# A change to a kernel

A Trainium2 kernel in raw Bass. Each change is traced through the code before it is run; then its result is given, and at the end why.

## The inputs

From the reference program:

~~~python
D_MODEL = 2048
BATCH = 1
SEQ = 512
DEPTH = 1
CHUNK = 64
HEAD_DIM = 128
SWA_Q_HEADS = 8
SWA_KV_HEADS = 2
SWA_GROUP = SWA_Q_HEADS // SWA_KV_HEADS
WINDOW = 128
WINDOW_CHUNKS = WINDOW // CHUNK
FOX_HEADS = 8
Q_BLOCK = 128
ROPE_THETA = 10000.0
D_FF = ((8 * D_MODEL // 3 + 255) // 256) * 256
EPS = 1e-6
NEG_INF = -1e30
SWA_Q_W = SWA_Q_HEADS * HEAD_DIM
SWA_KV_W = SWA_KV_HEADS * HEAD_DIM
FOX_W = FOX_HEADS * HEAD_DIM
IN_WIDTHS = (SWA_Q_W, SWA_KV_W, SWA_KV_W, FOX_W, FOX_W, FOX_W, FOX_HEADS, D_MODEL, D_MODEL)
IN_TOTAL = sum(IN_WIDTHS)
kernel_name = 'hybrid_swa_sink_fox_swiglu_adaln_block'
_drawn_inputs = setup_inputs
def setup_inputs(seed: int = 0) -> dict:
    key = jax.random.key(seed)
    ks = jax.random.split(key, 20)
    L, D = DEPTH, D_MODEL
    def nrm(k, shape, scale):
        return jax.random.normal(k, shape, jnp.float32) * scale
    return {
        'x': nrm(ks[0], (BATCH, SEQ, D), 1.0),
        'c': nrm(ks[1], (BATCH, D), 1.0),
        'w_ada': nrm(ks[2], (L, D, 6 * D), 0.5 * D ** -0.5),
        'b_ada': nrm(ks[3], (L, 6 * D), 0.01),
        'norm1_w': 1.0 + nrm(ks[4], (L, D), 0.02),
        'w_in': nrm(ks[5], (L, D, IN_TOTAL), D ** -0.5),
        'b_forget': 1.0 + nrm(ks[6], (L, FOX_HEADS), 0.5),
        'swa_q_norm_w': 1.0 + nrm(ks[7], (L, HEAD_DIM), 0.02),
        'swa_k_norm_w': 1.0 + nrm(ks[8], (L, HEAD_DIM), 0.02),
        'swa_sinks': nrm(ks[9], (L, SWA_Q_HEADS), 0.5),
        'fox_q_norm_w': 1.0 + nrm(ks[10], (L, HEAD_DIM), 0.02),
        'fox_k_norm_w': 1.0 + nrm(ks[11], (L, HEAD_DIM), 0.02),
        'w_o_swa': nrm(ks[12], (L, SWA_Q_W, D), SWA_Q_W ** -0.5),
        'w_o_fox': nrm(ks[13], (L, FOX_W, D), FOX_W ** -0.5),
        'w_out': nrm(ks[14], (L, D, D), D ** -0.5),
        'norm2_w': 1.0 + nrm(ks[15], (L, D), 0.02),
        'w_ffn_in': nrm(ks[16], (L, D, 2 * D_FF), D ** -0.5),
        'w_ffn_out': nrm(ks[17], (L, D_FF, D), D_FF ** -0.5),
    }
def setup_inputs(seed=0):
    import zlib
    import numpy as np
    out = dict(_drawn_inputs(seed))
    spreads = {}
    factors = {'b_ada': 5.848,
     'norm1_w': 8.0,
     'swa_q_norm_w': 8.0,
     'swa_k_norm_w': 8.0,
     'swa_sinks': 8.0,
     'fox_q_norm_w': 8.0,
     'fox_k_norm_w': 8.0,
     'norm2_w': 8.0}
    for name, (base, spread) in spreads.items():
        noise = np.random.default_rng([zlib.crc32(name.encode()), seed]).standard_normal(out[name].shape)
        drawn = base * np.exp(spread * noise) if base else spread * noise
        out[name] = __import__('jax').numpy.asarray(drawn.astype(out[name].dtype))
    for name, factor in factors.items():
        out[name] = (out[name] * factor).astype(out[name].dtype)
    return out
~~~

## The kernel

This version passes the check below. Parts that the changes do not touch are left out, as marked.

~~~python
from contextlib import ExitStack
import numpy as np
import concourse.bass as bass
from concourse import mybir
P = 128
ALU = mybir.AluOpType
ACT = mybir.ActivationFunctionType
F32 = mybir.dt.float32
F32R = mybir.dt.float32r
D = 2048
S = 512
TB = S // P
KD = D // P
# ... lines 14 to 30 left out
IN_TOTAL = G0 + 2 * D
UK = 4
UN = 2 * P
RING = 4
# ... lines 35 to 42 stand in the diff
A_R, A_N, A_I = F_R, 8, HQ
B_R, B_N, B_I = A_R + A_N * A_I, 8, HQ
B_LAST = 4
C_R, C_N, C_I = B_R + B_N * (B_I - 1) + B_LAST, 4, D // UN
D_R, D_N, D_I = C_R + C_N * C_I, 8, D // UN // 2
E_R = D_R + D_N * D_I
STEP = KD // UK
# ... lines 50 to 56 left out
HB = 2 * P
# ... lines 58 to 83 left out
assert sum(CHUNKS) == FG and CHUNKS[0] == CHUNKS[1] == PAIRS
# ... lines 85 to 103 left out
def build_block(nc, x, c, w_ada, b_ada, norm1_w, w_in, b_forget, swa_q_norm_w, swa_k_norm_w,
                swa_sinks, fox_q_norm_w, fox_k_norm_w, w_o_swa, w_o_fox, w_out, norm2_w,
                w_ffn_in, w_ffn_out, consts, out):
    with ExitStack() as ctx:
        def sem(name):
            return ctx.enter_context(nc.semaphore(name))
        T = 4 * S
        arena_base = (nc.sbuf_base + 31) // 32 * 32
        arena_bytes = nc.sbuf_usable_end - arena_base
        def at(name, offset, cols, dt=F32):
            assert offset + 4 * cols <= arena_bytes, (name, offset, cols)
            return nc.alloc_sbuf_tensor_at(name, [P, cols], dt, offset=arena_base + offset)
        H = 0
        STORE = H + 2 * KD * T
        RAW = STORE + 36 * T
# ... lines 119 to 121 left out
        ONES = SMALL + 2400
        FORGET = ONES + 4 * P
        TAB = FORGET + 2 * T
        WORK = TAB + 2 * T
# ... lines 126 to 131 left out
        x_rows = at("x_rows", STORE, TB * D)
        junk = at("junk", H, D)
        xn = at("xn", H + KD * T, KD * S)
        g_raw = [at("g_raw0", STORE + 17 * T, GK * GW), at("g_raw1", STORE + 14 * T, GK * GW)]
        g_hi = [at("g_hi0", STORE + 8 * T, GK * GW, F32R), at("g_hi1", STORE + 2 * T, GK * GW, F32R)]
        g_lo = [at("g_lo0", STORE + 11 * T, GK * GW, F32R), at("g_lo1", STORE + 5 * T, GK * GW, F32R)]
        g_first = [at("g_first_hi", H + 10 * T, GK * GW, F32R), at("g_first_lo", H + 13 * T, GK * GW, F32R)]
        x_raw = at("x_raw", STORE + 20 * T, KD * S)
        rot = at("rot", STORE, 10 * S)
        val = at("val", STORE + 10 * T, 10 * S)
        rot_r = at("rot_r", STORE, 10 * S, F32R)
        val_r = at("val_r", STORE + 10 * T, 10 * S, F32R)
        ones_r = at("ones_r", ONES, P, F32R)
        qf = at("qf", STORE + 20 * T, 8 * S)
        kf = at("kf", STORE + 28 * T, 8 * S)
        of_hi = at("of_hi", STORE + 20 * T, 8 * S, F32R)
        of_lo = at("of_lo", STORE + 28 * T, 8 * S, F32R)
        oa_hi = at("oa_hi", STORE + 2 * T, 8 * S, F32R)
        oa_lo = at("oa_lo", STORE + 12 * T, 8 * S, F32R)
        x2 = at("x2", STORE + 8 * T, KD * S)
        r2 = at("r2", STORE + 35 * T, S)
        mov = at("mov", H, PAIRS * 2 * CW, F32R)
        blocks_of = [at("blocks0", STORE + 24 * T, 8 * HB), at("blocks1", STORE + 28 * T, 8 * HB)]
        ht = at("ht", STORE + 32 * T, 2 * S)
        q12 = [at("q12_0", STORE + 34 * T, 2 * HB, F32R), at("q12_1", FORGET + 9 * T, 2 * HB, F32R)]
        u_stage = at("u_stage", STORE + 28 * T, 2 * CW, F32R)
        y_grp = [at("y_grp0", STORE + 28 * T, 4 * S), at("y_grp1", STORE + 32 * T, 4 * S)]
        out_st = at("out_st", H + 42 * T, 2 * TB * S)
        w_sum = [at("w_sum0", WHI + 14 * T, 4 * HB), at("w_sum1", FORGET + 7 * T, 4 * HB)]
        w_slot = [at("w_slot0", WHI, 2 * CW, F32R), at("w_slot1", WHI + 7 * T, 2 * CW, F32R),
                  at("w_slot2", FORGET, 2 * CW, F32R)]
        xr = at("xr", STORE + 24 * T, 4 * S)
        sq2 = at("sq2", STORE + 28 * T, 2 * S)
        sumsq = at("sumsq", STORE + 30 * T, S)
        small_all = at("small_all", SMALL, (ONES - SMALL) // 4)
        small, o = {}, 0
        for name, cols in (("ident", P), ("ones", P), ("mod", 6 * KD), ("bada", 6 * KD), ("vec", 52),
# ... lines 169 to 175 left out
        ident, ones, mod, bada, vec = (small[n] for n in ("ident", "ones", "mod", "bada", "vec"))
# ... lines 177 to 181 left out
        fq_rows = at("fq_rows", FORGET, S, F32R)
        fk_rows = at("fk_rows", FORGET + T, S, F32R)
        fq_set, fk_set = at("fq_set", FORGET, S), at("fk_set", FORGET + T, S)
        cos = at("cos", TAB, S)
        sin = at("sin", TAB + T, S)
        foxmask = at("foxmask", TAB, S)
# ... lines 188 to 194 stand in the diff
        full = at("full", W4, 4 * S)
        sq = at("sq", W4, 2 * S)
        sq_low = at("sq_low", W4, 2 * S, F32R)
# ... lines 198 to 203 left out
        BW = TAB + T + 8 * P
# ... lines 205 to 212 left out
        fz = at("fz", FORGET, 2 * S)
        bank = [ctx.enter_context(nc.psum_tensor(f"bank{b}", [P, S], F32)) for b in range(8)]
# ... lines 215 to 220 left out
        ada_mac, ada_summed, ada_cols = sem("ada_mac"), sem("ada_summed"), sem("ada_cols")
# ... lines 222 to 227 left out
        weights_ready = sem("weights_ready")
        g_landed = [sem("g_landed0"), sem("g_landed1")]
        x_squared, r_root, r_ready, diag_ready = (
# ... lines 231 to 236 stand in the diff
        tab_landed, vec_zeroed, y_rooted, x_rooted = sem("tab_landed"), sem("vec_zeroed"), sem("y_rooted"), sem("x_rooted")
        sink_set, sumsq_zero = sem("sink_set"), sem("sumsq_zero")
        f_act, f_dve = sem("f_act"), sem("f_dve")
# ... lines 240 to 244 left out
        y0_done, first_evicted, ramp_mod = sem("y0_done"), sem("first_evicted"), sem("ramp_mod")
# ... lines 246 to 290 left out
        after = {id(a): b for a, b in zip((ph_a, ph_b, ph_c), (ph_b, ph_c, ph_d))}
        def ahead(ph, i, j, last):
            j += LEAD
            n = B_LAST if last and ph is ph_b else ph["n"]
# ... lines 295 to 298 left out
            if ph is ph_d:
                return None
            return after[id(ph)], 0, j - n
        def numbers(ph, i, j):
            k = 2 if ph["ada"] is not None else 1
# ... lines 304 to 309 left out
        def sum_squares(dst, hi, low):
            nc.tensor.matmul(dst, lhsT=ones_r[:], rhs=hi, start=True, stop=False)
            return nc.tensor.matmul(dst, lhsT=ones_r[:], rhs=low, start=False, stop=True)
# ... lines 313 to 317 left out
        def y_rotate(eng, y):
# ... lines 319 to 329 left out
            dst = tile(rot, y) if isinstance(y, int) else rot[:, bass.ds((y - 1) * S + S, S)]
            eng.tensor_tensor(dst, hd, tmp, ALU.add).then_inc(y_chain, 1)
        def chunk(c):
            w = RG[c // STEP] * P
            slot = c % R_SLOTS * RING * UK * UN
            return ramp_w[:, slot:slot + 2 * UK * w].rearrange("p (b k n) -> p b k n", b=2, k=UK)
        def macs_to(c):
            p, j = divmod(c, STEP)
            return UK * STEP * RG0[p] + UK * (j + 1) * RG[p]
# ... lines 339 to 342 left out
        def raw_landed_at(v):
            return sum(16 if UNITS[n][0] == 2 else 32 for n in range(v % RING, v + 1, RING))
# ... lines 345 to 357 left out
            return w_sum[(v + 1) % 2]
        def ends(v):
            return UNITS[v][1] if 0 <= v < NV and UNITS[v][2] == UNITS[v][3] - 1 else None
        PLAIN_BANKS = (((0, 5), (1, 6)), ((4, 3), (2, 7)))
# ... lines 362 to 368 stand in the diff
        swa_blocks = [list(range(max(qb - 1, 0), qb + 1)) for qb in range(TB)]
        def starts(blocks):
            n, got = 0, []
            for b in blocks:
# ... lines 373 to 381 left out
        def _(sp):
# ... lines 383 to 385 left out
            def load(u, src, width=UN):
                dst = unit(w_raw, u).rearrange("p (k n) -> p k n", k=UK)
                sp.dma_start(dst[:, :, 0:width], src).then_inc(raw_landed[u % RING], 32)
            def load_pair(u, kq, col0, col1):
                dst = unit(w_raw, u).rearrange("p (k n) -> p k n", k=UK)
                for t, c0 in enumerate((col0, col1)):
                    sp.dma_start(dst[:, :, t * P:(t + 1) * P],
# ... lines 393 to 397 left out
            def summed(a):
                sp.wait_ge(ada_mac, UK * (a + 1))
            def load_first(p):
                k0 = p * GK
                dst = g_raw[p % 2][:].rearrange("p (k n) -> p k n", k=GK)
                for c0, a, b in ((KA0, 0, 4 * P), (G0 + D + (B_I - 1) * UN, 4 * P, GW)):
                    sp.dma_start(dst[:, :, a:b], w_in_k[:, k0:k0 + GK, c0:c0 + b - a]).then_inc(g_landed[p % 2], 16)
            def load_chunk(c):
                p, j = divmod(c, STEP)
                w = RG[p] * P
                for b, c0 in enumerate((D, 0)):
                    sp.dma_start(chunk(c)[:, b], w_ada_k[:, j * UK:(j + 1) * UK, c0 + RG0[p] * P:c0 + RG0[p] * P + w]
                                 ).then_inc(chunk_landed[c % R_SLOTS], 16)
            sp.wait_ge(vec_zeroed, 1)
            for v, r0 in ((c, 0), (norm1_w, KD), (norm2_w, 2 * KD)):
                sp.dma_start(vecrows[r0:r0 + KD, 0:P], v.rearrange("a (r p) -> (a r) p", p=P)).then_inc(vec_landed, 16)
            load_x(0)
# ... lines 415 to 421 stand in the diff
                load_chunk(n)
                if n in first_behind:
                    p = first_behind[n]
                    if p == 1:
                        sp.wait_ge(xn_ready, KD)
# ... lines 427 to 429 left out
            sp.wait_ge(ada_mac, macs_to(STEP * len(RG) - 2))
            with sp.Fori(0, A_I) as i:
                for j in range(A_N):
# ... lines 433 to 437 left out
                    summed(STEP * ADA_A + A_N * i + j - 2)
                    load_ada(A_U + 2 * j + 1, j % STEP, (2 * ADA_A + j // STEP * 2) * P + i * 2 * UN)
            summed(STEP * ADA_C - 1)
# ... lines 441 to 452 left out
            with sp.Fori(0, C_I) as i:
                for j in range(C_N):
# ... lines 455 to 457 left out
                    summed(STEP * ADA_C + C_N * i + j - 2)
                    load_ada(C_U + 2 * j + 1, j, 2 * ADA_C * P + i * UN)
            with sp.Fori(0, D_I) as i:
                for j in range(D_N):
                    split(D_R + D_N * i + j - 2)
                    load(D_U + 2 * j, w_out_k[:, (j % 4) * UK:(j % 4 + 1) * UK, bass.ds((j // 4) * UN + i * 2 * UN, UN)])
                    summed(STEP * ADA_D + D_N * i + j - 2)
                    load_ada(D_U + 2 * j + 1, j % STEP, (2 * ADA_D + j // STEP * 2) * P + i * 2 * UN)
            summed(STEP * (ADA_D + 2 * D_I) - 1)
            split(E_R - 1)
            for v, (part, g, s, steps, p, ch, n) in enumerate(UNITS):
# ... lines 469 to 472 left out
                dst = e_raw_slot(v).rearrange("p (k n) -> p k n", k=2)
                if part < 2:
                    for half, c0 in enumerate((DFF + g * HB, g * HB)):
                        sp.dma_start(dst[:, :, half * HB:(half + 1) * HB],
                                     w_fi_k[:, 2 * p:2 * p + 2, c0:c0 + HB]).then_inc(e_raw[v % RING], 16)
                else:
                    sp.dma_start(dst, w_fo_k[:, 2 * p:2 * p + 2, n * 2 * HB:(n + 1) * 2 * HB]
# ... lines 480 to 490 left out
        def _(pe):
            def gemm(r, slot, hi, lo, k0, banks, first, last, ready=None, reads=None, ks=range(UK)):
# ... lines 493 to 495 left out
                for k in ks:
                    if ready is not None:
                        pe.wait_ge(ready, reads(k0 + k))
                    for t, b in enumerate(banks):
                        cols = slice(k * UN + t * P, k * UN + (t + 1) * P)
                        first_k, last_k = first and k == 0, last and k == UK - 1
                        xh, xl = tile(hi, k0 + k), tile(lo, k0 + k)
                        nc.tensor.matmul(bank[b][:], lhsT=whi[:, cols], rhs=xh, start=first_k, stop=False)
                        nc.tensor.matmul(bank[b][:], lhsT=whi[:, cols], rhs=xl, start=False, stop=False)
                        mm = nc.tensor.matmul(bank[b][:], lhsT=wlo[:, cols], rhs=xh, start=False, stop=last_k)
                if ks[-1] == UK - 1:
                    mm.then_inc(unit_done, 1)
            def cols_of_step(s):
                pe.wait_ge(ada_summed, s + 3)
                pe.wait_ge(col_copied, s + 1)
                for t in range(2):
                    mm = nc.tensor.matmul(bank[4][:, t:t + 1], lhsT=ada_sum[:, t * P:(t + 1) * P],
                                          rhs=ones[:, 0:1], start=True, stop=True)
                mm.then_inc(ada_cols, 1)
# ... lines 515 to 519 left out
            for tb in range(TB):
                pe.wait_ge(x_landed[tb], 16)
                for q in range(4):
                    if tb:
                        pe.wait_ge(xt_copied if q < 2 else xt_dve, 2 * tb + q % 2 - 1)
                    for k in range(4 * q, 4 * q + 4):
                        mm = nc.tensor.transpose(bank[q][:, k % 4 * P:(k % 4 + 1) * P],
                                                 x_rows[:, tb * D + k * P:tb * D + (k + 1) * P], ident[:])
                    mm.then_inc(x_turned, 1)
            def normalised(k):
                if k >= len(NORM_BANKS):
                    pe.wait_ge(xn_copied, k - len(NORM_BANKS) + 1)
                for tb in range(TB):
                    mm = nc.tensor.matmul(bank[NORM_BANKS[k % len(NORM_BANKS)]][:, tb * P:(tb + 1) * P],
                                          lhsT=x_rows[:, tb * D + k * P:tb * D + (k + 1) * P],
                                          rhs=diag[:, tb * P:(tb + 1) * P], start=True, stop=True)
                mm.then_inc(xn_ready, 1)
# ... lines 537 to 551 stand in the diff
                    pe.wait_ge(lo_done, p + 1)
# ... lines 553 to 567 stand in the diff
                        mm.then_inc(y0_done, 1)
                if kk == GK - 1:
                    mm.then_inc(unit_done, 1)
            pe.wait_ge(xt_copied, 2 * TB)
            pe.wait_ge(xt_dve, 2 * TB)
            pe.wait_ge(vecs_copied, 2)
# ... lines 574 to 587 stand in the diff
                else:
                    pe.wait_ge(act_evicted, evicted)
                    pe.wait_ge(first_evicted, 2)
                pe.wait_ge(y_stats, y + 1)
                pe.wait_ge(y_sq_low, y + 1)
                sum_squares(bank[6][:], y_sq_hi(y), tile(sq_low, 0))
                for tb in range(TB):
                    mm = nc.tensor.transpose(bank[7][:, tb * P:(tb + 1) * P],
                                             sq[:, S + tb * P:S + (tb + 1) * P], ident[:])
                mm.then_inc(y_posts, 1)
            y_post(0, None)
            for i in range(A_I):
                for j in range(A_N):
# ... lines 601 to 613 left out
                    if j == (4 if i else 5):
# ... lines 615 to 618 left out
                        for t in range(2):
                            mm = sum_squares(bank[4 + t][:], x_sq_hi(i, t), tile(sq_low, t))
                        mm.then_inc(x_posts, 1)
# ... lines 622 to 624 left out
            def probabilities(where, n):
                pe.wait_ge(p_scaled, n)
                for b, (bk, cb) in enumerate(where):
                    mm = nc.tensor.transpose(bank[bk][:, cb * P:(cb + 1) * P], logits[:, b * P:(b + 1) * P], ident[:])
                mm.then_inc(p_turned, 1)
            def weighted_values(blocks, n):
# ... lines 631 to 634 left out
                for qb, b0 in enumerate(starts(blocks)):
                    for m, kb in enumerate(blocks[qb]):
                        mm = nc.tensor.matmul(bank[4][:, qb * P:(qb + 1) * P], lhsT=v_head[:, kb * P:(kb + 1) * P],
                                              rhs=pt[:, (b0 + m) * P:(b0 + m + 1) * P],
                                              start=m == 0, stop=m == len(blocks[qb]) - 1)
                mm.then_inc(pv_done, 1)
            for h in range(B_I):
                late = 1 if h == 0 else 0
                for j in range(B_N if h < B_I - 1 else B_LAST):
# ... lines 644 to 653 left out
                    if j == late:
# ... lines 655 to 659 left out
                        for qb in range(TB):
# ... lines 661 to 663 left out
                            mm = nc.tensor.matmul(bank[4 + qb][:, 0:n], lhsT=fq_head[:, qb * P:(qb + 1) * P],
                                                  rhs=fk_rows[:, 0:n], start=False, stop=True)
                        mm.then_inc(s_done, 1)
                    if j == 2 + late:
                        probabilities(fox_pt, 2 * h + 1)
                    if j == 3 + late:
                        weighted_values(fox_blocks, 2 * h + 1)
                        pe.wait_ge(q_copied, 2 * h + 2)
                        for qb in range(TB):
                            bk, c0 = swa_at[qb]
                            kb = swa_blocks[qb]
                            mm = nc.tensor.matmul(bank[bk][:, c0:c0 + len(kb) * P],
# ... lines 676 to 678 left out
                        mm.then_inc(s_done, 1)
# ... lines 680 to 718 left out
            for t in range(2):
                pe.wait_ge(x2_squared, KD - 1 + t)
                mm = nc.tensor.matmul(bank[4][:], lhsT=ones[:], rhs=tile(sq2, t), start=False, stop=t == 1)
            mm.then_inc(r2_sum, 1)
# ... lines 723 to 733 left out
            def plain_unit(v, g, s):
# ... lines 735 to 737 left out
                for k in range(2):
                    for part in range(2):
                        for t in range(2):
                            b = bank[PLAIN_BANKS[g][1 - part][t]]
                            cols = slice((2 * k + part) * HB + t * P, (2 * k + part) * HB + (t + 1) * P)
                            wh, wl = slot_hi(v)[:, cols], slot_lo(v)[:, cols]
                            if k == 0:
                                for n, (xh, xl) in enumerate(((q12h, q12l), (blk(mov_hi(s), 1), blk(mov_lo(s), 1)))):
                                    dst = b[:, (lo_tok, hi_tok)[n]]
# ... lines 747 to 752 left out
                            else:
# ... lines 754 to 758 left out
                                mm = nc.tensor.matmul(b[:], lhsT=wl, rhs=later[0], start=False, stop=last,
                                                      skip_group_check=True)
                mm.then_inc(e_unit, 1)
            def turn_block(g, tb, bk):
# ... lines 763 to 767 left out
                for q in range(4):
                    mm = nc.tensor.transpose(bank[bk][:, q * P:(q + 1) * P],
                                             y_grp[n % 2][:, q * S + tb * P:q * S + (tb + 1) * P], ident[:])
                mm.then_inc(o_turned, 1)
            pe.wait_ge(x2_done, KD + 4)
            pe.wait_ge(r2_root, 1)
            for v, (part, g, s, steps, p, ch, n) in enumerate(UNITS):
# ... lines 775 to 786 left out
                for idx, (bk, wb, qb) in enumerate(products):
                    if s == 0:
                        bank_free(idx, g)
                    xh, xl = blk(mov_hi(s), qb), blk(mov_lo(s), qb)
                    for t in range(2):
                        cols = slice(wb * HB + t * P, wb * HB + (t + 1) * P)
                        wh, wl = slot_hi(v)[:, cols], slot_lo(v)[:, cols]
                        dst = bank[bk][:, t * HB:(t + 1) * HB]
                        last = s == steps - 1
                        nc.tensor.matmul(dst, lhsT=wh, rhs=xh, start=s == 0 and t == 0, stop=False,
                                         skip_group_check=True)
                        nc.tensor.matmul(dst, lhsT=wh, rhs=xl, start=False, stop=False, skip_group_check=True)
                        mm = nc.tensor.matmul(dst, lhsT=wl, rhs=xh, start=False, stop=last, skip_group_check=True)
                    if last and idx < BLOCKS - 1:
                        mm.then_inc(prod_done, 1)
                mm.then_inc(e_unit, 1)
# ... lines 803 to 810 left out
        def _(act):
            def split(ph, i, j, last):
                at_ = ahead(ph, i, j, last)
                if at_ is None:
# ... lines 815 to 820 left out
                nc.scalar.activation(view[1], view[0], ACT.Copy).then_inc(hi_done, 1)
            def copy_cols(s):
                act.wait_ge(ada_cols, s + 2)
                act.wait_ge(mod_ready, s + 1)
                nc.scalar.activation(colraw[:], bank[4][:, 0:2], ACT.Copy).then_inc(col_copied, 1)
# ... lines 826 to 832 left out
            for tb in range(TB):
# ... lines 834 to 841 left out
                for q in range(2):
                    act.wait_ge(x_turned, 4 * tb + q + 1)
                    nc.scalar.activation(x_raw[:].rearrange("p (k n) -> p k n", k=KD)[:, 4 * q:4 * q + 4,
                                                                                     tb * P:(tb + 1) * P],
                                         bank[q][:].rearrange("p (k n) -> p k n", k=4), ACT.Copy
                                         ).then_inc(xt_copied, 1)
            def copy_norm(k):
                act.wait_ge(xn_ready, k + 1)
                nc.scalar.activation(tile(xn, k), bank[NORM_BANKS[k % len(NORM_BANKS)]][:], ACT.Copy).then_inc(xn_copied, 1)
            def first_high(p):
# ... lines 852 to 854 left out
                nc.scalar.activation(first_hi(p)[:], g_raw[p % 2][:], ACT.Copy).then_inc(hi_done, 1)
            def h_tile(n, k, t, src, a, b, whole):
                act.wait_ge(h_ready, n + 1)
                nc.scalar.activation(tile(whole, t), src, ACT.Identity, scale=a, bias=b).then_inc(h_full, 1)
                act.wait_ge(h_full, n + 1)
                nc.scalar.activation(tile(h_hi, k), tile(whole, t), ACT.Copy).then_inc(h_hi_done, 1)
# ... lines 861 to 863 left out
            nc.scalar.activation(fl_hi[:], fl_raw[:], ACT.Copy).then_inc(fl_hi_done, 1)
            first_high(0)
            for k in range(KD - 2, KD):
                copy_norm(k)
            for p, (k0, n_k) in enumerate(zip(RG0, RG)):
                if p:
                    first_high(k0 // GK)
                act.wait_ge(ada_cols, 1 + k0 + n_k)
                for half in range(k0, k0 + n_k, GK):
                    if half > k0:
                        first_high(half // GK)
                    for r0, c0 in ((KD, 0), (0, n_k)):
                        for k in range(half, half + GK):
                            n, c = r0 + k, c0 + k - k0
                            mod_op = nc.scalar.activation(mod[:, n:n + 1], bank[4][:, c:c + 1], ACT.Identity,
                                                          bias=bada[:, n:n + 1])
                    mod_op.then_inc(ramp_mod, 1)
                    act.wait_ge(ramp_mod, half // GK + 1)
                    for k in range(half, half + GK):
                        n = KD + k
                        a1_op = nc.scalar.activation(a1[:, k:k + 1], mod[:, n:n + 1], ACT.Identity,
                                                     scale=vec[:, n:n + 1], bias=vec[:, n:n + 1])
                    a1_op.then_inc(scale_ready, 1)
                    act.wait_ge(xn_copied, KD)
                    act.wait_ge(scale_ready, half // GK + 1)
                    if half == 10:
                        act.wait_ge(unit_done, 4)
                    for k in range(half, half + GK):
                        h_tile(k, k, k % 2, tile(xn, k), col(a1, k), col(mod, k), full)
            def y_evict(y, b, done=None):
# ... lines 894 to 896 left out
                nc.scalar.activation(tile(rot, y), bank[b][:], ACT.Identity, scale=wy[:, w:w + 1])
                nc.scalar.activation(tile(sq, 1), bank[b + 1][:], ACT.Copy).then_inc(done or act_evicted, 1)
            def y_roots(y):
                act.wait_ge(y_posts, y + 1)
                nc.scalar.activation(tile(rs, 0), bank[6][:], ACT.Sqrt, bias=eps[:], scale=1.0 / DH).then_inc(y_rooted, 1)
                nc.scalar.activation(tile(val, y), bank[7][:], ACT.Copy).then_inc(y_stats, 1)
# ... lines 903 to 905 left out
            act.wait_ge(ramp_mod, G_N)
# ... lines 907 to 913 left out
            act.wait_ge(unit_done, G_N - 1)
# ... lines 915 to 921 left out
            act.wait_ge(unit_done, G_N)
            act.wait_ge(ada_mac, UK * STEP * ADA0_STEPS)
# ... lines 924 to 933 left out
            nc.scalar.activation(fq_rows[:], fq_set[:], ACT.Copy)
            nc.scalar.activation(fk_rows[:], fk_set[:], ACT.Copy).then_inc(f_dve, 1)
            act.wait_ge(f_dve, 1)
            nc.scalar.activation(fz[0:HQ, S:2 * S], bank[5][0:HQ, :], ACT.Identity, bias=bf[0:HQ, :]
                                 ).then_inc(first_evicted, 1)
            act.wait_ge(gate_early, 16)
            def forget():
                for n, (f, b) in enumerate(((ACT.Exp, 0.0), (ACT.Ln, ones[0:HQ, 0:1]))):
# ... lines 942 to 994 left out
            def high_output(dst, n):
                act.wait_ge(pv_done, n + 2)
                nc.scalar.activation(dst, bank[4][:], ACT.Copy).then_inc(o_hi_done, 1)
            def swa_turned(h):
                act.wait_ge(p_turned, 2 * h + 2)
                nc.scalar.activation(pt[:, 4 * P:7 * P], bank[6][:, 0:3 * P], ACT.Copy).then_inc(pt_act, 1)
            def head_pair(h, last):
                for j in range(B_LAST if last else B_N):
# ... lines 1003 to 1005 left out
                    if j == 3:
                        act.wait_ge(p_turned, 2 * h + 1)
                        nc.scalar.activation(pt[:, 4 * P:7 * P], bank[5][:, 0:3 * P], ACT.Copy)
                        nc.scalar.activation(pt[:, 7 * P:10 * P], bank[6][:, 0:3 * P], ACT.Copy).then_inc(pt_act, 1)
# ... lines 1010 to 1027 left out
            def merge(i, last):
# ... lines 1029 to 1037 left out
                for t in range(2):
                    nc.scalar.activation(tile(h_hi, 2 * i + t), tile(gates, t), ACT.Copy).then_inc(m_hi_done, 1)
            merge(0, False)
            each(act, C_I, merge, 1)
            def high_p(v):
# ... lines 1043 to 1047 left out
                if v < V0:
                    nc.scalar.activation(blk(slot_hi(v), 0, 4), e_raw_slot(v), ACT.Copy).then_inc(hi_p, 1)
                else:
                    nc.scalar.activation(blk(slot_hi(v), 0, 3), blk(e_raw_slot(v), 1, 3), ACT.Copy).then_inc(hi_p, 1)
            def high_s(v):
                act.wait_ge(sums_done, 3 * (v - V0) + 3)
                nc.scalar.activation(blk(slot_hi(v), 3, 4), sums(v)[:], ACT.Copy).then_inc(hi_s, 1)
# ... lines 1055 to 1073 left out
            def h2_block(s):
                if s >= 2:
                    act.wait_ge(t_ready, s - 1)
                for t in range(2):
                    k = 2 * s + t
                    act.wait_ge(h2_scaled, k + 1)
                    dst = blocks_of[s % 2][:].rearrange("p (b n) -> p b n", n=HB)[:, t:4:2, :]
# ... lines 1081 to 1083 left out
            def h2_high(s):
# ... lines 1085 to 1091 left out
                nc.scalar.activation(blk(mov_hi(s), 0, 3), blk(b, 1, 3), ACT.Copy).then_inc(h2_hi, 1)
            def h2_high_t(s):
                act.wait_ge(h2_comb, 3 * s + 3)
                nc.scalar.activation(blk(mov_hi(s), 3, 4), blk(blocks_of[s % 2], 4, 4), ACT.Copy).then_inc(h2_hi_t, 1)
# ... lines 1096 to 1104 left out
            def evict(g):
# ... lines 1106 to 1110 left out
                nc.scalar.activation(blk(b0, 4, 2), bank[0][:], ACT.Copy).then_inc(ev_act, 1)
                act.wait_ge(prod_done, 6 * (g - PG) + 5)
                nc.scalar.activation(blk(b0, 0, 2), bank[4][:], ACT.Copy).then_inc(ev_act, 1)
# ... lines 1114 to 1117 left out
            def u_high(g):
# ... lines 1119 to 1123 left out
                nc.scalar.activation(u_stage[:, 0:CW], blk(b0, 1, 7), ACT.Copy).then_inc(u_hi_done, 1)
            def copy_out(m, bk):
# ... lines 1126 to 1129 left out
                nc.scalar.activation(tile(out_st, (n % 2) * TB + tb), bank[bk][:], ACT.Copy).then_inc(o_copied, 1)
# ... lines 1131 to 1148 left out
            for w in range(V0, NV):
# ... lines 1150 to 1152 left out
                if ends(w) is not None:
                    evict(ends(w))
                g = ends(w - 1)
                if g is not None and PG <= g < FG:
                    silu(g)
                g = ends(w - 3)
                if g is not None and 0 < g < FG:
# ... lines 1160 to 1169 left out
        def _(dve):
            v = nc.vector
            def split(ph, i, j, last):
                at_ = ahead(ph, i, j, last)
                if at_ is None:
# ... lines 1175 to 1181 left out
                if p["ada"] is not None:
                    acc = ada_acc if p is ph_a else ada_acc2
                    mac(p["ada"] + p["n"] // STEP * ii + jj // STEP, jj % STEP, p["u"] + 2 * jj + 1,
                        ii * (2 * p["n"] // RING), acc, jj // STEP % 2, p is not ph_a)
            def mac(s, kq, u, uses, accs, s_set, strict):
                dve.wait_ge(raw_landed[u % RING], (u // RING + uses) * 32 + 32)
                w = unit(w_raw, u)
                for k in range(UK):
                    acc = accs[:, (2 * s_set + k % 2) * UN:(2 * s_set + k % 2 + 1) * UN]
                    wk, ck = w[:, k * UN:(k + 1) * UN], cact[:, kq * UK + k:kq * UK + k + 1]
                    if kq == 0 and k < 2:
                        if k == 0:
                            dve.wait_ge(ada_summed, s + (2 if strict else 1))
                        v.tensor_scalar(acc, wk, ck, None, ALU.mult).then_inc(ada_mac, 1)
                    else:
                        dve.wait_ge(ada_mac, s * STEP * UK + kq * UK + k - 1)
                        v.scalar_tensor_tensor(out=acc, in0=wk, scalar=ck, in1=acc, op0=ALU.mult,
                                               op1=ALU.add).then_inc(ada_mac, 1)
            v.memset(vecrows[:], 0.0).then_inc(vec_zeroed, 1)
            v.memset(eps[:], EPS)
            v.memset(ones[:], 1.0).then_inc(ones_set, 1)
            dve.wait_ge(ones_set, 1)
            v.tensor_copy(ones_r[:], ones[:])
# ... lines 1205 to 1219 left out
            def ramp_mac(p, m):
                c, k = STEP * p + m // UK, m % UK
                if k == 0:
                    dve.wait_ge(chunk_landed[c % R_SLOTS], 32 * (c // R_SLOTS + 1))
# ... lines 1224 to 1231 stand in the diff
                    v.scalar_tensor_tensor(out=acc, in0=wk, scalar=ck, in1=acc, op0=ALU.mult,
                                           op1=ALU.add).then_inc(ada_mac, RG[p])
            def first_low(p):
# ... lines 1235 to 1245 left out
                for tb in range(TB):
                    v.tensor_scalar(diag[:, tb * P:(tb + 1) * P], ident[:], rr[:, tb:tb + 1], None,
                                    ALU.mult).then_inc(diag_ready, 1)
# ... lines 1249 to 1256 stand in the diff
                        diagonals()
                    ramp_mac(p, m)
                    if (p, m) == (1, 0):
                        forget_low()
                    if (p, m) in h_behind:
# ... lines 1262 to 1267 stand in the diff
            def y_low(y):
                dve.wait_ge(y_squared, y + 1)
                v.tensor_tensor(tile(sq_low, 0), tile(sq, 0), y_sq_hi(y).bitcast(F32), ALU.subtract
# ... lines 1271 to 1286 left out
            def forget():
# ... lines 1288 to 1291 left out
                v.tensor_tensor_scan(f0, z, z, 0.0, ALU.add, ALU.min).then_inc(f_dve, 1)
# ... lines 1293 to 1331 left out
            def masked(blocks, where, mask, n, stats, h=None):
                dve.wait_ge(masks_landed, 32)
                if h is not None:
# ... lines 1335 to 1337 left out
                for qb, b0 in enumerate(starts(blocks)):
# ... lines 1339 to 1341 left out
                    v.tensor_tensor_reduce(out=logits[:, b0 * P:b0 * P + w], in0=bank[bk][:, c0:c0 + w],
                                           in1=mask[:, wide - w:wide], scale=1.0, scalar=-3.0e38, op0=ALU.add,
# ... lines 1344 to 1349 left out
            def normalise(blocks, n, h=None):
                dve.wait_ge(p_done, n)
                if h is not None:
                    v.tensor_tensor(rowsum[:], rowsum[:], esink[:], ALU.add).then_inc(sums_added, 1)
# ... lines 1354 to 1360 left out
            def low_output(dst, hi, n):
                dve.wait_ge(o_hi_done, n)
                v.tensor_tensor(dst, bank[4][:], hi.bitcast(F32), ALU.subtract).then_inc(o_ready, 1)
# ... lines 1364 to 1395 left out
            def merge(i, last):
# ... lines 1397 to 1413 left out
                for t in range(2):
                    v.tensor_tensor(tile(gates, t), tile(gates, t), tile(gates, 2 + t), ALU.add).then_inc(m_step, 1)
# ... lines 1416 to 1421 left out
            def residual(i, q):
# ... lines 1423 to 1425 left out
                for t in range(2):
                    v.scalar_tensor_tensor(out=tile(x2, 2 * d + t), in0=bank[(2, 0)[q] + t][:],
                                           scalar=col(mod, 2 * KD + 2 * d + t), in1=tile(xr, 2 * q + t),
                                           op0=ALU.mult, op1=ALU.add).then_inc(x2_done, 1)
# ... lines 1430 to 1507 left out
            def plain_product(g):
                for t in range(2):
                    dve.wait_ge(sg_done, 2 * g + t + 1)
                    dst = b0[:].rearrange("p (b n) -> p b n", n=HB)[:, t:4:2, :]
# ... lines 1512 to 1514 left out
            def evict(g, w, tail=False):
# ... lines 1516 to 1520 left out
                v.tensor_tensor(c11, bank[1][:], c11, ALU.add).then_inc(ev_dve, 1)
# ... lines 1522 to 1525 left out
                v.tensor_tensor(c21, bank[6][:], c12, ALU.add).then_inc(ev_dve, 1)
                dve.wait_ge(ev_act, 2 * (g - PG) + 2)
                v.tensor_tensor(c12, c12, d, ALU.add).then_inc(ev_dve, 1)
                dve.wait_ge(ev_dve, 7 * (g - PG) + 3)
                v.tensor_tensor(d, c21, d, ALU.add).then_inc(ev_dve, 1)
# ... lines 1531 to 1533 left out
                v.tensor_tensor(c21, bank[3][:], c21, ALU.add).then_inc(ev_dve, 1)
# ... lines 1535 to 1541 left out
            def u_product(g):
                dve.wait_ge(ev_dve, 7 * (g - PG) + 6)
                for t in range(2):
                    dve.wait_ge(sg_done, 2 * g + t + 1)
                    dst = blk(b0, 2 - 2 * t, 2)
                    v.tensor_tensor(dst, blk(b0, 4 + 2 * t, 2), dst, ALU.mult).then_inc(u_mul, 1)
# ... lines 1548 to 1551 left out
            def accumulate(g, blocks):
# ... lines 1553 to 1555 left out
                for b in blocks:
# ... lines 1557 to 1560 left out
                    v.scalar_tensor_tensor(out=y, in0=blk(b0, b), scalar=mod[:, m:m + 1], in1=y,
                                           op0=ALU.mult, op1=ALU.add).then_inc(y_acc, 1)
# ... lines 1563 to 1624 left out
        def _(pool):
# ... lines 1626 to 1637 left out
            def add_halves(s, accs, s_set):
                pool.wait_ge(ada_mac, s * (STEP * UK) + STEP * UK)
                pool.wait_ge(ada_cols, s + 1)
                even, odd = (accs[:, (2 * s_set + n) * UN:(2 * s_set + n + 1) * UN] for n in range(2))
                g.tensor_tensor(ada_sum[:], even, odd, ALU.add).then_inc(ada_summed, 1)
            def add_bias(s, ct):
                pool.wait_ge(col_copied, s + 2)
                g.tensor_tensor(col(mod, ct, 2), colraw[:], col(bada, ct, 2), ALU.add).then_inc(mod_ready, 1)
# ... lines 1646 to 1698 left out
            def add_squares(d):
                for t in range(2):
                    pool.wait_ge(x2_squared, 2 * d + t + 1)
                    pool.wait_ge(x2_summed, 2 * d + t + 2)
                    g.tensor_tensor(sumsq[:], sumsq[:], tile(sq2, t), ALU.add).then_inc(x2_summed, 1)
# ... lines 1704 to 1783 left out
~~~

## The check

Each version is built for the chip and then run in the instruction-level simulator with its race detector on. The run must end, and the outputs must be finite and agree with the reference within bounds. A version can fail by a data race, a semaphore race, a deadlock, NaN or inf, wrong values, a read of memory that it has not written, or a refusal by the build. The simulator fills memory that was never written with NaN and refuses most reads of bytes that still belong to an earlier tile.

## Change 1, to the kernel above

~~~diff
--- before.py
+++ after.py
@@ -35,8 +35,8 @@
 LEAD = 3
 GK = 2
 G_N = KD // GK
-RG = (2,) * G_N
-RG0 = tuple(range(0, KD, 2))
+RG = (2, 4, 4, 2, 2, 2)
+RG0 = (0, 2, 6, 10, 12, 14)
 R_SLOTS = 3
 GW = 6 * P
 F_R = G_N
@@ -188,7 +188,11 @@
         swamask = at("swamask", TAB + T, 2 * P)
         ada_acc = at("ada_acc", WORK, 4 * UN)
         ramp_acc = [(at("ramp_even0", TAB, S), at("ramp_odd0", TAB + T, S)),
-                    (at("ramp_even1", FORGET, S), at("ramp_odd1", FORGET + T, S))] * (G_N // 2)
+                    (at("ramp_even1", FORGET, 2 * S), at("ramp_odd1", WORK, 2 * S)),
+                    (at("ramp_even2", TAB, 2 * S), at("ramp_odd2", STORE, 2 * S)),
+                    (at("ramp_even3", WORK, S), at("ramp_odd3", WORK + T, S)),
+                    (at("ramp_even4", FORGET, S), at("ramp_odd4", FORGET + T, S)),
+                    (at("ramp_even5", TAB, S), at("ramp_odd5", TAB + T, S))]
         ada_acc2 = at("ada_acc2", FORGET, 4 * UN)
         ada_sum = at("ada_sum", WORK + 16 * UN, UN)
         W4 = WORK + 20 * UN
@@ -231,6 +235,7 @@
             sem("x_squared"), sem("r_root"), sem("r_ready"), sem("diag_ready"))
         x_turned, xt_copied, xt_dve, x_spilled, xn_ready, xn_copied = (
             sem("x_turned"), sem("xt_copied"), sem("xt_dve"), sem("x_spilled"), sem("xn_ready"), sem("xn_copied"))
+        ramp_summed = sem("ramp_summed")
         gate_done, gate_out, gate_early = sem("gate_done"), sem("gate_out"), sem("gate_early")
         h_full, h_hi_done, h_ready = sem("h_full"), sem("h_hi_done"), sem("h_ready")
         act_evicted = sem("act_evicted")
@@ -362,7 +367,8 @@
         FIRST_SLOT = {1: 0, 2: 1, 4: 0, 5: 1, 6: 0, 7: 1}
         FIRST_AFTER = {3: 0, 4: 1, 5: 2, 6: 4, 7: 5}
         NORM_BANKS = (0, 1, 2, 3, 5, 6, 7)
-        COLS_BEHIND = {2 * p - 2: p for p in range(1, G_N)}
+        COLS_AMONG = {1: 1, 5: 2, 7: 3, 11: 4, 13: 5}
+        FILL = {0: 8, 1: 22, 2: 4, 5: 8, 6: 3, 14: 5}
         TAIL = (2, 3, 0, 1)
         OUT_BLOCK = ((0, 0), (1, 0), (0, HB), (1, HB), (2, HB), (3, HB), (2, 0), (3, 0))
         fox_blocks = [list(range(qb + 1)) for qb in range(TB)]
@@ -415,7 +421,7 @@
             load_x(1)
             load_x(2)
             load_x(3)
-            first_behind = {2: 0, 8: 1, 10: 2, 13: 3, 17: 4, 21: 5, 25: 6, 29: 7}
+            first_behind = {2: 0, 7: 1, 8: 2, 10: 3, 12: 4, 14: 5, 17: 6, 20: 7}
             for n in range(STEP * len(RG)):
                 if n >= R_SLOTS:
                     sp.wait_ge(ada_mac, macs_to(n - R_SLOTS))
@@ -537,15 +543,15 @@
             def fill(b, times):
                 for n in range(times):
                     nc.tensor.matmul(bank[b][:, 2 * P:4 * P], lhsT=ones[:], rhs=small_all[:, 0:2 * P], start=True, stop=True)
-            def ramp_cols(p):
+            def begin_cols(p):
                 if p:
                     pe.wait_ge(ramp_mod, RG0[p] // GK)
-                pe.wait_ge(ada_mac, macs_to(STEP * p + STEP - 1))
-                for t in range(2 * RG[p]):
-                    for n in range(2):
-                        mm = nc.tensor.matmul(bank[4][:, t:t + 1], lhsT=ramp_acc[p][n][:, t * P:(t + 1) * P],
-                                              rhs=ones[:, 0:1], start=n == 0, stop=n == 1)
-                mm.then_inc(ada_cols, RG[p])
+                pe.wait_ge(ramp_summed, p + 1)
+            def ramp_col(p, t):
+                mm = nc.tensor.matmul(bank[4][:, t:t + 1], lhsT=ramp_acc[p][0][:, t * P:(t + 1) * P],
+                                      rhs=ones[:, 0:1], start=True, stop=True)
+                if t == 2 * RG[p] - 1:
+                    mm.then_inc(ada_cols, RG[p])
             def first_unit(k):
                 p, kk = divmod(k, GK)
                 if kk == 0:
@@ -553,15 +559,21 @@
                 pe.wait_ge(h_ready, k + 3)
                 whi, wlo = first_hi(p), first_lo(p)
                 xh, xl = tile(h_hi, k), tile(h_lo, k)
+                among, columns = COLS_AMONG.get(k), 0
                 for t, b in ((4, 2), (5, 3), (0, 6), (2, 7), (None, 5), (1, 0), (3, 1)):
                     if t is None:
                         wh, wl, dst = fl_hi[:, k * HQ:(k + 1) * HQ], fl_lo[:, k * HQ:(k + 1) * HQ], bank[b][0:HQ, :]
                     else:
                         cols = slice(kk * GW + t * P, kk * GW + (t + 1) * P)
                         wh, wl, dst = whi[:, cols], wlo[:, cols], bank[b][:]
-                    nc.tensor.matmul(dst, lhsT=wh, rhs=xh, start=k == 0, stop=False)
-                    nc.tensor.matmul(dst, lhsT=wh, rhs=xl, start=False, stop=False)
-                    mm = nc.tensor.matmul(dst, lhsT=wl, rhs=xh, start=False, stop=k == KD - 1)
+                    for w, x in ((wh, xh), (wh, xl), (wl, xh)):
+                        mm = nc.tensor.matmul(dst, lhsT=w, rhs=x, start=k == 0 and w is wh and x is xh,
+                                              stop=k == KD - 1 and w is wl)
+                        if among is not None and columns < 2 * RG[among] and not (w is wl and kk == GK - 1 and t == 3):
+                            if columns == 0:
+                                begin_cols(among)
+                            ramp_col(among, columns)
+                            columns += 1
                     if k == KD - 1 and t == 5:
                         mm.then_inc(gate_done, 1)
                     if k == KD - 1 and t == 2:
@@ -574,14 +586,15 @@
             pe.wait_ge(diag_ready, TB)
             for k in range(KD):
                 normalised(k)
-            ramp_cols(0)
+            begin_cols(0)
+            for t in range(2 * RG[0]):
+                fill(4, 1)
+                ramp_col(0, t)
             pe.wait_ge(xn_copied, KD)
-            fill(7, 8)
             pe.wait_ge(fl_ready, 1)
             for k in range(KD):
+                fill(7 if k == 0 else 4, FILL.get(k, 0))
                 first_unit(k)
-                if k in COLS_BEHIND:
-                    ramp_cols(COLS_BEHIND[k])
             def y_post(y, evicted):
                 if isinstance(y, int) and y == 0:
                     pe.wait_ge(first_evicted, 1)
@@ -1224,8 +1237,10 @@
                 wk, ck = chunk(c)[:, :, k, :], cact[:, m:m + 1]
                 acc = ramp_acc[p][m % 2][:].rearrange("p (b n) -> p b n", b=2)
                 if m < 2:
+                    if p == 2:
+                        dve.wait_ge(xn_ready, KD)
                     if p >= 2:
-                        dve.wait_ge(ramp_mod, RG0[p - 1] // GK)
+                        dve.wait_ge(ramp_mod, (1, 3, 3, 5)[p - 2])
                     v.tensor_scalar(acc, wk, ck, None, ALU.mult).then_inc(ada_mac, RG[p])
                 else:
                     dve.wait_ge(ada_mac, UK * STEP * RG0[p] + RG[p] * (m - 1))
@@ -1249,8 +1264,9 @@
             def forget_low():
                 dve.wait_ge(fl_hi_done, 1)
                 v.tensor_tensor(fl_lo[:], fl_raw[:], fl_hi[:].bitcast(F32), ALU.subtract).then_inc(fl_ready, 1)
-            h_behind = {(k // 2 + 1, 8 + 2 * (k % 2)): k for k in range(KD - 2)}
-            w_behind = {(1, 1): 0} | {(p, 12): p for p in range(1, G_N)}
+            h_behind = {(1, 7): 0, (1, 8): 1, (2, 5): 2, (2, 6): 3, (2, 8): 4, (2, 9): 5, (3, 10): 6, (3, 12): 7,
+                        (3, 14): 8, (3, 15): 9, (4, 10): 10, (4, 12): 11, (5, 11): 12, (5, 13): 13}
+            w_behind = {(1, 1): 0, (1, 12): 1, (2, 7): 2, (2, 12): 3, (3, 13): 4, (4, 2): 5, (4, 14): 6, (5, 14): 7}
             for p in range(len(RG)):
                 for m in range(UK * STEP):
                     if (p, m) == (0, 0):
@@ -1262,6 +1278,8 @@
                         h_low(h_behind[p, m])
                     if (p, m) in w_behind:
                         first_low(w_behind[p, m])
+                dve.wait_ge(ada_mac, macs_to(STEP * p + STEP - 1))
+                v.tensor_tensor(ramp_acc[p][0][:], ramp_acc[p][0][:], ramp_acc[p][1][:], ALU.add).then_inc(ramp_summed, 1)
             for k in range(RG0[-1], KD):
                 h_low(k)
             dve.wait_ge(ramp_mod, G_N)
~~~

### Trace

1. Hunks in diff order.
- `RG`/`RG0` go from eight groups of 2 to groups of 2,4,4,2,2,2 at 0,2,6,10,12,14; this reshapes the chunks and `ada_mac` steps.
- `ramp_acc` becomes six pairs over FORGET, WORK, TAB and STORE.
- A new semaphore `ramp_summed` is added.
- `COLS_AMONG` replaces `COLS_BEHIND`, and a `FILL` table is added.
- `first_behind` is retimed.
- `ramp_cols` splits into `begin_cols` and `ramp_col`, with one start/stop matmul per column in bank 4.
- `first_unit` weaves those columns in, and fills move to bank 4 for k>0.
- The DVE first-write waits change.
- `h_behind` and `w_behind` are retimed, and a DVE sum is added per group.

2. Counts. `macs_to(c)` is 16·RG0[p]+4(j+1)·RG[p]. Group 1, j=3 gives 32+64=96, and group 2 starts from 16·6=96. The last gives 224+32=256, as before. Chunks number 24, and the last `first_behind` key is 20. A wide chunk is 2·4·512=4096 columns, exactly the slot stride RING·UK·UN=4096. The declaration of `ramp_w` and any tenant of the upper half slots are left out, so nothing is claimed there.

3. Does ACT read the right column? Chunk half b=0 holds D columns and b=1 holds 0 columns. For group 1 (k0=2, n_k=4), the half at 4 reads c=2,3 for KD+k and c=6,7 for k. `ramp_col` writes t=0..7, with t<4 from half 0. These agree. `ada_cols` rises by 4 on t=7, meeting `1 + k0 + n_k`=7, given the same base of 1 that the old counts used.

4. Do eight columns fit in a unit? There are 21 woven places, or 20 in an odd k because of the t==3, wl exclusion. All eight are issued early. `mm` in `first_unit` is untouched by `ramp_col`, so `unit_done` and `gate_done` still attach to the unit's own matmul.

5. Accumulator reuse. T is 2048 bytes, so 2*S columns are 2T.
- Group 1: even spans FORGET..TAB, odd spans WORK..WORK+4096, ending where `ada_sum` begins. Other early tenants of WORK are in left-out lines.
- Group 2: TAB..WORK, over group 0. The wait `ramp_mod`>=1 means ACT has consumed group 0's columns, so PE has read even0.
- odd2 is STORE..STORE+2T, inside `x_rows`. `dve.wait_ge(xn_ready, KD)` covers every `normalised` read. `g_hi1` starts at STORE+2T, so it touches without overlapping.
- Group 3: WORK over odd1, wait 3, which is group 1 complete.
- Group 4: FORGET over even1, wait 3.
- Group 5: TAB over even2, wait 5, which is group 2 complete. 2T each fits.
The last group now sits in TAB where a FORGET group used to be. The cos/sin load is left out.

6. The added sum. `dve.wait_ge(ada_mac, macs_to(STEP * p + STEP - 1))` waits for every multiply of the group, so the same-engine read after write is covered by a semaphore. Both inputs are fp32 SBUF at the same partitions, with output over in0, element for element. PE waits `ramp_summed`>=p+1 before reading. Only DVE increments it, in order. `begin_cols(p)` also waits `ramp_mod`>=RG0[p]/2: for p=1, 1; p=2, 3; p=5, 7. Each is exactly all halves before p, so bank 4's columns are rewritten only after ACT read them.

7. Can the retimed loop stall? First trips: h_low(0) at (1,7) needs ACT's tile 0, hence columns 0, hence the sum after (0,15). Unit 1 needs h_low(1) at (1,8), then group 1's sum. h_low(2) at (2,5) needs `ada_cols` from unit 1, which depends on nothing later. Middle: unit 5 needs h_low(5) at (2,9) and sum 2. h_low(6) at (3,10) follows. Unit 7 needs h 7 at (3,12) and sum 3, and h 10 at (4,10) follows. Last: unit 11 needs h 11 at (4,12) and sum 4, then h 12 at (5,11). Unit 13 needs h 13 at (5,13) and sum 5. Then h_low(14), h_low(15) come after the loop. No cycle.

8. Weights. The body of `first_low` is left out; `FIRST_AFTER` gives pair dependencies. low(3) at (2,12) follows pair 0, which finishes after sum 1. low(4) at (3,13) follows pair 1. low(5) at (4,2) follows pair 2, which needs sum 2. low(6) at (4,14) follows pair 4, with h 9 at (3,15). low(7) at (5,14) follows pair 5, with h 11 at (4,12). For loads, `load_first(3)` after chunk 10 would need low(1) at (1,12), on chunk 7; `load_first(4)` after 12 needs low(2) at (2,7), on chunk 9; 5 after 14 needs (2,12), on chunk 11; 6 after 17 needs (3,13), on chunk 15; 7 after 20 needs (4,2), on chunk 16. ACT's `half == 10` wait for `unit_done` 4 comes after the group 3 columns of unit 7, which itself finishes without ACT.

9. Fills. `fill(7,8)` at k=0 follows `xn_copied`>=KD, and unit 0 opens bank 7 later with start. `fill(4, ...)` writes columns 256..511 with start, clearing bank 4's bits. Does that harm a partial sum? Every `ramp_col` is start and stop, so none is open. The old even/odd pair would have been exposed; the DVE sum removes it.

10. Is bank 4 being read during a fill? At k=1 and k=5, ACT's reads of the earlier group are behind h_low(0) and h_low(4), for which units 0 and 4 waited. At k=2 the fill of 4 comes after unit 1, which raised `ada_cols`; ACT may then be reading columns 0..7 of bank 4, including the later half's at k=4,5. No printed wait orders this; the `h_ready` wait stands inside `first_unit(2)`, after the fill. The same holds at k=6 and k=14. The bytes are disjoint: columns 0..7 against 256..511, so values are unaffected. The Trainium skill's PSUM page, however, states that PE write and ACT read in one bank and quadrant at once collide whatever the columns. Whether this fails depends on the accesses being judged by bank or by bytes.

11. Weighing. Counts, aliases, waits and columns close. The one open place is step 10: unordered, byte-disjoint sharing of bank 4 at k=2, 6 and 14; if it counts, the result is B. Nothing printed makes values wrong or blocks progress. The riskiest new SBUF access is `ramp_odd2` over `x_rows`, closed by `dve.wait_ge(xn_ready, KD)`. The forecast is a narrow pass, with a bank conflict as the main alternative.

Verdict before the run: it passes the check (chance of passing: 62 in 100).

### Result

The version failed with a data race.

~~~text
PsumBankConflict: PSUM bank conflict (core 0): Activation READ(bank4) and the earlier PE WRITE(bank4) both use PSUM bank 4, partitions 0-31, and nothing orders them: the earlier instruction is PE instruction #221 and engine Activation is only synchronized with PE instructions through #205.
Prior Instruction I-1994 :  PE Matmult out=[dt.float32@bank4_set+256:[[512, 128], [1, 256]]] in=[dt.float32@small_all_98_set:[[600, 128], [1, 256]], dt.float32@small_all_98_set+128:[[600, 128], [1, 128]]] start_tensor_calc=True stop_tensor_calc=True tile_size=(128, 128) tile_position=(0, 0) 
Current Instruction I-19966 : ACT Activation wait:S[ada_cols]>=7 out=[dt.float32@small_all_98_set+274:[[600, 128], [1, 1]]] in=[dt.float32@bank4_set:[[512, 128], [1, 1]], dt.float32@small_all_98_set+370:[[600, 128], [1, 1]], 1, 0] func=ActivationFunctionType.Identity 
~~~

## Trying a fix

Step 10 found this. The message's PE write at `bank4_set+256` is `fill(4, ...)` at k=2; its Activation read at column 0 waits `ada_cols>=7`, group 1. Fills at k=6 and k=14 repeat it. Each needs every half of the preceding column group counted in `ramp_mod`: 3, 5, 8.

~~~diff
--- before.py
+++ after.py
@@ -594,4 +594,7 @@
             pe.wait_ge(fl_ready, 1)
             for k in range(KD):
+                if k in FILL and k - 1 in COLS_AMONG:
+                    p = COLS_AMONG[k - 1]
+                    pe.wait_ge(ramp_mod, (RG0[p] + RG[p]) // GK)
                 fill(7 if k == 0 else 4, FILL.get(k, 0))
                 first_unit(k)
~~~

The waits put all of ACT's reads of groups 1, 2 and 5 before the fills at k=2, 6 and 14; k=1 and 5 are already ordered. The main risk is a stall: ACT's later half must not need the waiting unit. Tiles 3, 7 and 13 need only low tiles 1, 5 and 11, and the pair dependencies also end earlier. A second fault in retimed loads or left-out aliases stays possible. Chance of passing: 76 in 100.

The patched version passed the check.

The run confirms that, with the three waits in place, the check finds no race and no deadlock; the patched version was not run on a chip. It does not prove each wait alone. The patch cures the fault, but units 2 and 6 now also wait for the later half's `ramp_mod`, giving up that overlap. "need only low tiles" is false: tiles 3, 7 and 13 also follow ACT's waits on `ada_cols`, which the columns of units 1, 5 and 11 meet, and `act.wait_ge(unit_done, 4)` precedes tile 13 too. None of these needs the unit that waits. That the pair dependencies end earlier rests on left-out lines.

## Why change 1 failed

The deciding rule is in the Trainium skill's PSUM page: engines are kept apart by bank and quadrant, not by bytes, and the check applies it by asking for an order. Before the change, `fill(7, 8)` stayed out of bank 4, and `ramp_cols` waited for `ramp_mod` before writing it again.

A chip would be exposed too. The page measures a TensorE write against a ScalarE read in one bank and quadrant, at disjoint columns included, as `PSUM_COLLISION` with wrong data read when they overlap in time (not run for this kernel).

The trace in hindsight. Step 10 found the exact pair and the three places, k=2, 6 and 14, and even cited the page's rule. It then wrote "Whether this fails depends on the accesses being judged by bank or by bytes" and left open what was already settled: the page says columns do not matter, and the check fails a version for a data race. Step 11 ranked this unordered pair below a "narrow pass". Step 10's phrase "values are unaffected" is also wrong for a chip, where colliding reads mostly return wrong data.

Step 9's remark that "The old even/odd pair would have been exposed" does not follow. Printed fills come before `ramp_col(0, t)` or between units, never inside one column's pair.

The patched version adds the order that step 10 found missing, and it passed.

To carry over. When filler matmuls are moved into a PSUM bank that another engine accesses in the same 32-partition quadrants, require an order between the filler and each of those accesses, whichever comes first, and do not accept disjoint columns as an order.
